# Gate and output-projection hand-off in a two-layer attention trunk: readiness-driven consumption of the gated heads, with the second layer's gate chunks reordered

A Trainium2 kernel in Tile, reviewed for correctness before it was run.

## The reference

~~~python
import jax, jax.numpy as jnp
from jax import lax
import numpy as np
D_MODEL = 1024
BATCH = 1
SEQ = 512
DEPTH = 2
HEAD_DIM = 128
N_MEM_TOK = 256
MEM_HEADS = 4
MEM_W = MEM_HEADS * HEAD_DIM
A_GROUPS = ((128, 1), (512, 4), (2048, 16))
N_A_GROUPS = len(A_GROUPS)
A_HEADS = 8
A_W = A_HEADS * HEAD_DIM
B_Q_HEADS = 8
B_KV_HEADS = 2
B_GROUP = B_Q_HEADS // B_KV_HEADS
B_W = B_Q_HEADS * HEAD_DIM
B_KV_W = B_KV_HEADS * HEAD_DIM
MIX_W = A_W
BRANCH_W = MIX_W + MEM_W
IN_A = 3 * N_A_GROUPS * A_W + MEM_W + BRANCH_W
IN_B = B_W + 2 * B_KV_W + MEM_W + BRANCH_W
ROPE_THETA = 500000.0
ROT_DIM_A = HEAD_DIM // 4
AXIAL_THETA = 10000.0
GRID_W = 64
Q_BLOCK = 128
EPS = 1e-6
N_A = (DEPTH + 1) // 2
N_B = DEPTH // 2
kernel_name = 'hybrid_dilated_axial_gqa_encoder'
def rmsnorm(x, g):
    xf = x.astype(jnp.float32)
    y = xf * lax.rsqrt(jnp.mean(xf * xf, axis=-1, keepdims=True) + EPS)
    return (y * g.astype(jnp.float32)).astype(x.dtype)
def rope_angles(pos, dim, theta):
    inv = theta ** (-jnp.arange(0, dim, 2, dtype=jnp.float32) / dim)
    return pos.astype(jnp.float32)[:, None] * inv[None, :]
def apply_rope(x, ang):
    half = ang.shape[-1]
    rd = 2 * half
    shape = (1, ang.shape[0]) + (1,) * (x.ndim - 3) + (half,)
    cos = jnp.cos(ang).reshape(shape)
    sin = jnp.sin(ang).reshape(shape)
    xf = x.astype(jnp.float32)
    x1 = xf[..., :half]
    x2 = xf[..., half:rd]
    out = jnp.concatenate([x1 * cos - x2 * sin, x2 * cos + x1 * sin, xf[..., rd:]], axis=-1)
    return out.astype(x.dtype)
def dilated_window_attention(q, k, v, window, dilation):
    Bn, S, H, E = q.shape
    r = window // (2 * dilation)
    L = S // dilation
    nb = -(-L // r)
    Lp = nb * r
    def sub(a):
        return a.reshape(Bn, L, dilation, H, E).transpose(0, 2, 1, 3, 4)
    qb = jnp.pad(sub(q), ((0, 0), (0, 0), (0, Lp - L), (0, 0), (0, 0))).reshape(Bn, dilation, nb, r, H, E)
    def key_blocks(a):
        ap = jnp.pad(sub(a), ((0, 0), (0, 0), (r, Lp - L + r), (0, 0), (0, 0)))
        ap = ap.reshape(Bn, dilation, nb + 2, r, H, E)
        return jnp.concatenate([ap[:, :, :-2], ap[:, :, 1:-1], ap[:, :, 2:]], axis=3)
    kb = key_blocks(k)
    vb = key_blocks(v)
    qi = jnp.arange(nb)[:, None, None] * r + jnp.arange(r)[None, :, None]
    kj = (jnp.arange(nb)[:, None, None] - 1) * r + jnp.arange(3 * r)[None, None, :]
    valid = (jnp.abs(qi - kj) <= r) & (kj >= 0) & (kj < L)
    s = jnp.einsum('bdnqhe,bdnkhe->bdnhqk', qb, kb).astype(jnp.float32)
    s = jnp.where(valid[None, None, :, None], s, -jnp.inf)
    m = jnp.max(s, axis=-1, keepdims=True)
    p = jnp.exp(s - m)
    den = jnp.sum(p, axis=-1, keepdims=True)
    o = jnp.einsum('bdnhqk,bdnkhe->bdnqhe', (p / den).astype(v.dtype), vb)
    lse = (m + jnp.log(den))[..., 0]
    o = o.reshape(Bn, dilation, Lp, H, E)[:, :, :L].transpose(0, 2, 1, 3, 4).reshape(Bn, S, H, E)
    lse = lse.transpose(0, 1, 2, 4, 3).reshape(Bn, dilation, Lp, H)[:, :, :L]
    lse = lse.transpose(0, 2, 1, 3).reshape(Bn, S, H)
    return o, lse
def mixer_dilated(qkv, qn_g, kn_g, ang):
    Bn, S, _ = qkv.shape
    qkv = qkv.reshape(Bn, S, 3, N_A_GROUPS, A_HEADS, HEAD_DIM)
    q = rmsnorm(qkv[:, :, 0], qn_g[:, None, :])
    k = rmsnorm(qkv[:, :, 1], kn_g[:, None, :])
    v = qkv[:, :, 2]
    q = apply_rope(q, ang) * (HEAD_DIM ** -0.5)
    k = apply_rope(k, ang)
    outs, lses = [], []
    for g, (window, dilation) in enumerate(A_GROUPS):
        o_g, l_g = dilated_window_attention(q[:, :, g], k[:, :, g], v[:, :, g], window, dilation)
        outs.append(o_g)
        lses.append(l_g)
    o = jnp.stack(outs, axis=2)
    w = jax.nn.softmax(jnp.stack(lses, axis=2), axis=2)
    o = jnp.sum(w[..., None].astype(o.dtype) * o, axis=2)
    return o.reshape(Bn, S, A_W)
def mixer_axial_gqa(q, k, v, qn_g, kn_g, ang):
    Bn, S, _ = q.shape
    q = rmsnorm(q.reshape(Bn, S, B_Q_HEADS, HEAD_DIM), qn_g)
    k = rmsnorm(k.reshape(Bn, S, B_KV_HEADS, HEAD_DIM), kn_g)
    v = v.reshape(Bn, S, B_KV_HEADS, HEAD_DIM)
    q = apply_rope(q, ang) * (HEAD_DIM ** -0.5)
    k = apply_rope(k, ang)
    n_qb = S // Q_BLOCK
    qb = q.reshape(Bn, n_qb, Q_BLOCK, B_KV_HEADS, B_GROUP, HEAD_DIM).transpose(1, 0, 2, 3, 4, 5)
    def block(qi):
        s = jnp.einsum('bqhge,bshe->bhgqs', qi, k).astype(jnp.float32)
        p = jax.nn.softmax(s, axis=-1).astype(v.dtype)
        return jnp.einsum('bhgqs,bshe->bqhge', p, v)
    o = lax.map(block, qb)
    return o.transpose(1, 0, 2, 3, 4, 5).reshape(Bn, S, B_W)
def memory_attention(q_mem, mem_h, w_kv, qn_g, kn_g):
    Bn, S, _ = q_mem.shape
    N = mem_h.shape[1]
    q = rmsnorm(q_mem.reshape(Bn, S, MEM_HEADS, HEAD_DIM), qn_g) * (HEAD_DIM ** -0.5)
    kv = jnp.einsum('bnd,de->bne', mem_h, w_kv).reshape(Bn, N, 2, MEM_HEADS, HEAD_DIM)
    k = rmsnorm(kv[:, :, 0], kn_g)
    v = kv[:, :, 1]
    s = jnp.einsum('bqhe,bkhe->bhqk', q, k).astype(jnp.float32)
    p = jax.nn.softmax(s, axis=-1).astype(v.dtype)
    return jnp.einsum('bhqk,bkhe->bqhe', p, v).reshape(Bn, S, MEM_W)
def setup_inputs(seed: int = 0) -> dict:
    key = jax.random.key(seed)
    ks = jax.random.split(key, 16)
    nrm = jax.random.normal
    f32 = jnp.float32
    return {
        'x': nrm(ks[0], (BATCH, SEQ, D_MODEL), f32),
        'mem': nrm(ks[1], (BATCH, N_MEM_TOK, D_MODEL), f32),
        'norm_g': 1.0 + 0.01 * nrm(ks[2], (DEPTH, D_MODEL), f32),
        'mem_norm_g': 1.0 + 0.01 * nrm(ks[3], (DEPTH, D_MODEL), f32),
        'w_mem_kv': nrm(ks[4], (DEPTH, D_MODEL, 2 * MEM_W), f32) * D_MODEL ** -0.5,
        'mem_qn_g': 1.0 + 0.01 * nrm(ks[5], (DEPTH, HEAD_DIM), f32),
        'mem_kn_g': 1.0 + 0.01 * nrm(ks[6], (DEPTH, HEAD_DIM), f32),
        'w_out': nrm(ks[7], (DEPTH, BRANCH_W, D_MODEL), f32) * BRANCH_W ** -0.5,
        'w_in_a': nrm(ks[8], (N_A, D_MODEL, IN_A), f32) * D_MODEL ** -0.5,
        'qn_a': 1.0 + 0.01 * nrm(ks[9], (N_A, N_A_GROUPS, HEAD_DIM), f32),
        'kn_a': 1.0 + 0.01 * nrm(ks[10], (N_A, N_A_GROUPS, HEAD_DIM), f32),
        'w_in_b': nrm(ks[11], (N_B, D_MODEL, IN_B), f32) * D_MODEL ** -0.5,
        'qn_b': 1.0 + 0.01 * nrm(ks[12], (N_B, HEAD_DIM), f32),
        'kn_b': 1.0 + 0.01 * nrm(ks[13], (N_B, HEAD_DIM), f32),
    }
def reference(x, mem, norm_g, mem_norm_g, w_mem_kv, mem_qn_g, mem_kn_g, w_out,
              w_in_a, qn_a, kn_a, w_in_b, qn_b, kn_b):
    S = x.shape[1]
    ROWS = S // GRID_W
    pos = jnp.arange(S, dtype=jnp.int32)
    row = jnp.repeat(jnp.arange(ROWS, dtype=jnp.int32), GRID_W)
    col = jnp.tile(jnp.arange(GRID_W, dtype=jnp.int32), ROWS)
    ang_a = rope_angles(pos, ROT_DIM_A, ROPE_THETA)
    ang_b = jnp.concatenate([rope_angles(row, HEAD_DIM // 2, AXIAL_THETA),
                             rope_angles(col, HEAD_DIM // 2, AXIAL_THETA)], axis=-1)
    for i in range(DEPTH):
        h = rmsnorm(x, norm_g[i])
        mem_h = rmsnorm(mem, mem_norm_g[i])
        j = i // 2
        if i % 2 == 0:
            proj = jnp.einsum('bsd,de->bse', h, w_in_a[j])
            n_qkv = 3 * N_A_GROUPS * A_W
            qkv = proj[..., :n_qkv]
            q_mem = proj[..., n_qkv:n_qkv + MEM_W]
            gate = proj[..., n_qkv + MEM_W:]
            o_mix = mixer_dilated(qkv, qn_a[j], kn_a[j], ang_a)
        else:
            proj = jnp.einsum('bsd,de->bse', h, w_in_b[j])
            c1 = B_W
            c2 = c1 + B_KV_W
            c3 = c2 + B_KV_W
            c4 = c3 + MEM_W
            o_mix = mixer_axial_gqa(proj[..., :c1], proj[..., c1:c2], proj[..., c2:c3],
                                    qn_b[j], kn_b[j], ang_b)
            q_mem = proj[..., c3:c4]
            gate = proj[..., c4:]
        o_mem = memory_attention(q_mem, mem_h, w_mem_kv[i], mem_qn_g[i], mem_kn_g[i])
        y = jnp.concatenate([o_mix, o_mem], axis=-1) * jax.nn.silu(gate)
        x = x + jnp.einsum('bse,ed->bsd', y, w_out[i])
    return x
_drawn_inputs = setup_inputs
def setup_inputs(seed=0):
    import zlib
    import numpy as np
    out = dict(_drawn_inputs(seed))
    spreads = {}
    factors = {'norm_g': 8.0,
     'mem_norm_g': 8.0,
     'mem_qn_g': 8.0,
     'mem_kn_g': 8.0,
     'qn_a': 8.0,
     'kn_a': 8.0,
     'qn_b': 8.0,
     'kn_b': 8.0}
    for name, (base, spread) in spreads.items():
        noise = np.random.default_rng([zlib.crc32(name.encode()), seed]).standard_normal(out[name].shape)
        drawn = base * np.exp(spread * noise) if base else spread * noise
        out[name] = __import__('jax').numpy.asarray(drawn.astype(out[name].dtype))
    for name, factor in factors.items():
        out[name] = (out[name] * factor).astype(out[name].dtype)
    return out
~~~

## The kernel before

This version read memory that it had not written, or went out of bounds:

~~~text
RuntimeError: Attempt to read data for sbuf tensor y_8598 (id: 1541) accessed memory that's potentially conflicting with
  - pbT_8853 (line 60, id: 1583)
~~~

~~~python
import math
from contextlib import ExitStack
import numpy as np
import concourse.bass as bass
import concourse.tile as tile
from concourse import mybir
from concourse._compat import with_exitstack
F32 = mybir.dt.float32
F32R = mybir.dt.float32r
AF = mybir.ActivationFunctionType
ALU = mybir.AluOpType
AX = mybir.AxisListType
PSUM = bass.MemoryType.PSUM
DRAM = bass.MemoryType.DRAM
D, S, NM = 1024, 512, 256
EPS = 1e-6
QS = 128 ** -0.5
TCKW = {}
NBIG, NS2, NWL = 14, 9, 3
BULK, ACTIVE = 2, 1
class Driver:
    def __init__(self):
        self.slot = 0
        self.urgent = []
        self.bulk = []
    def spawn(self, gen, delay=0):
        self.urgent.append([self.slot + delay, gen])
    def later(self, gen, delay=0):
        self.bulk.append([self.slot + delay, gen])
    def _step(self, q, t):
        try:
            t[0] = self.slot + max(1, next(t[1]))
        except StopIteration:
            q.remove(t)
    def tick(self, bulk=None):
        self.slot += 1
        for t in list(self.urgent):
            if t[0] <= self.slot:
                self._step(self.urgent, t)
        n = bulk or BULK
        for t in self.bulk[:ACTIVE]:
            if n and t[0] <= self.slot:
                self._step(self.bulk, t)
                n -= 1
    def drain(self):
        while self.urgent or self.bulk:
            self.tick(ACTIVE)
@with_exitstack
def trunk_kernel(ctx: ExitStack, tc: tile.TileContext, x, mem, wall, norm_g, mem_norm_g, gcol,
                 qn_a, kn_a, qn_b, kn_b, ident_d, mask_d, tab_a, tab_b, out):
    nc = tc.nc
    V, A, G, T = nc.vector, nc.scalar, nc.gpsimd, nc.tensor
    pool = ctx.enter_context(tc.tile_pool(name="pool", bufs=1))
    small = ctx.enter_context(tc.tile_pool(name="small", bufs=6))
    psum = ctx.enter_context(tc.tile_pool(name="psum", bufs=4, space=PSUM))
    dram = ctx.enter_context(tc.tile_pool(name="dram", bufs=4, space=DRAM))
    ctx.enter_context(tc.manual_schedule())
    drv = Driver()
    def big(dt=F32, name="big"):
        return pool.tile([128, 2048], dt, tag="big", name=name, bufs=NBIG)
    def s2(dt=F32, name="s2"):
        return pool.tile([128, 512], dt, tag="s2", name=name, bufs=NS2)
    def osum(name):
        return pool.tile([128, S], F32, tag="osum", name=name, bufs=12)
    def pj(name="pj"):
        return psum.tile([128, 512], F32, tag="pj", name=name, bufs=4)
    def at(name="at"):
        return psum.tile([128, 512], F32, tag="at", name=name, bufs=4)
    def sm(n, name):
        return small.tile([128, n], F32, tag="sm%d" % n, name=name)
    def split(hi, lo, src, act=True):
        if act:
            A.copy(hi, src)
        else:
            V.tensor_copy(hi, src)
        V.tensor_tensor(lo, src, hi.bitcast(F32), ALU.subtract)
    def mm3(o, lh, ll, rh, rl, start, stop):
        T.matmul(o, lh, rh, start=start, stop=False, skip_group_check=True)
        T.matmul(o, lh, rl, start=False, stop=False, skip_group_check=True)
        T.matmul(o, ll, rh, start=False, stop=stop, skip_group_check=True)
    n_pieces = wall.shape[0]
    landed, ready = [], []
    count = {"dma": 0, "split": 0}
    def w_dma():
        i = count["dma"]
        if i < n_pieces:
            count["dma"] += 1
            wl = pool.tile([128, 1024], F32, tag="wl", name="wl", bufs=NWL)
            nc.sync.dma_start(wl, wall[i])
            landed.append(wl)
    def w_split():
        if count["split"] < n_pieces:
            count["split"] += 1
            wl = landed.pop(0)
            wh = pool.tile([128, 2, 512], F32R, tag="wh", name="wh", bufs=4)
            wo = pool.tile([128, 2, 512], F32R, tag="wo", name="wo", bufs=4)
            fl = wh.rearrange("p a b -> p (a b)")
            A.copy(fl, wl)
            V.tensor_tensor(wo.rearrange("p a b -> p (a b)"), wl, fl.bitcast(F32), ALU.subtract)
            ready.append((wh, wo))
            w_dma()
    def w_unit():
        r = []
        for _ in range(2):
            wh, wo = ready.pop(0)
            r += [(wh[:, k], wo[:, k]) for k in range(2)]
        return r
    def chunk(units, nb, group, evac, pre=None):
        ps = [None] * nb
        for u in range(units):
            w = w_unit()
            for b in range(nb):
                if pre:
                    pre(u, b)
                if u == 0:
                    ps[b] = pj()
                group(w, u, b, ps[b])
                if nb == 4:
                    if b in (0, 1):
                        w_split()
                else:
                    w_split()
                if u == units - 1:
                    drv.spawn(evac(b, ps[b]), 1)
                drv.tick()
    def rstd_of(ss, n):
        r = sm(n, "rstd")
        e = sm(n, "mse")
        G.tensor_scalar(e, ss, EPS, None, ALU.add)
        G.tensor_tensor(r, e, half[:, 0:n], ALU.pow)
        return r
    ident = pool.tile([128, 128], F32, name="ident")
    mask = pool.tile([128, 512], F32, name="mask")
    gc = pool.tile([128, 10], F32, name="gc")
    half = pool.tile([128, 8], F32, name="half")
    V.memset(half, -0.5)
    class Act:
        def __init__(self, n, name):
            per = 2048 // n
            self.tiles = [[big(F32R, name).rearrange("p (k t) -> p k t", t=n) for _ in range(8 // per)] for _ in range(2)]
            self.part = [[t[:, k] for t in ts for k in range(per)] for ts in self.tiles]
            self.per = per
        def block(self, part, j, cs):
            k = 4 * j
            return self.tiles[part][k // self.per][:, k % self.per:k % self.per + 4, cs]
    def norm_1(xb):
        ss = sm(1, "ss")
        xg = big(name="xg")[:, 0:1024]
        A.activation(xg, xb, AF.Square, scale=1.0 / 32.0, accum_out=ss)
        return xg, rstd_of(ss, 1)
    def norm_2(xb, xg, r, row):
        V.scalar_tensor_tensor(xg, xb, r, row, ALU.mult, ALU.mult)
    def norm_3(xg, dst, c0, j):
        p = at("xT")
        for k in range(4):
            T.transpose(p[:, k * 128:(k + 1) * 128], xg[:, (4 * j + k) * 128:(4 * j + k + 1) * 128], ident)
        cs = slice(c0, c0 + 128)
        split(dst.block(0, j, cs), dst.block(1, j, cs), p.rearrange("p (k t) -> p k t", k=4))
    def nat(b):
        return lambda act, p, k: act.part[p][k][:, b * 128:(b + 1) * 128]
    def strided(c):
        return lambda act, p, k: act.part[p][k].rearrange("p (a c) -> p a c", c=4)[:, :, c]
    NAT = [nat(b) for b in range(4)]
    STR = [strided(b) for b in range(4)]
    def proj_t(act, sels, evac, pre=None):
        def group(w, u, b, p):
            for k in range(4):
                kk = 4 * u + k
                mm3(p, sels[b](act, 0, kk), sels[b](act, 1, kk), w[k][0], w[k][1], kk == 0, kk == 7)
        chunk(2, len(sels), group, evac, pre)
    def proj_e(act, evac):
        def group(w, u, b, p):
            cs = slice(b * 128, (b + 1) * 128)
            for k in range(4):
                kk = 4 * u + k
                mm3(p, w[k][0][:, cs], w[k][1][:, cs], act.part[0][kk], act.part[1][kk], kk == 0, kk == 7)
        chunk(2, 4, group, evac)
    def head_sq(p, n=4):
        ss = sm(n, "hss")
        for j in range(n):
            jk = small.tile([128, 128], F32, tag="junk", name="junk", bufs=2)
            A.activation(jk, p[:, j * 128:(j + 1) * 128], AF.Square, scale=QS, accum_out=ss[:, j:j + 1])
        return rstd_of(ss, n)
    def head_mul(p, r, n=4):
        xn = s2(name="xn").rearrange("p (a b) -> p a b", a=4)
        V.tensor_tensor(xn[:, 0:n], p.rearrange("p (a b) -> p a b", a=4)[:, 0:n],
                        r[:, 0:n, None].to_broadcast([128, n, 128]), ALU.mult)
        return xn
    def transpose4(xn, n=4):
        p = at("qT")
        for j in range(n):
            T.transpose(p[:, j * 128:(j + 1) * 128], xn[:, j, :], ident)
        return p.rearrange("p (a b) -> p a b", a=4)
    gq_m = [gc[:, 6 + i:7 + i] for i in range(2)]
    gk_m = [gc[:, 8 + i:9 + i] for i in range(2)]
    def mem_norm(M, row, layer):
        nc.sync.dma_start(row, mem_norm_g[layer:layer + 1, :].to_broadcast([128, D]))
        t = big(name="m").rearrange("p (b d) -> p b d", b=2)
        for b in range(2):
            nc.sync.dma_start(t[:, b], mem[b * 128:(b + 1) * 128, :])
        yield 3
        n = [norm_1(t[:, b]) for b in range(2)]
        yield 1
        for b in range(2):
            norm_2(t[:, b], *n[b], row)
        yield 1
        for b in range(2):
            for j in range(2):
                norm_3(n[b][0], M, b * 128, j)
            yield 1
    def scaled_split(hi, lo, q, g):
        A.activation(hi, q, AF.Copy, scale=g)
        V.scalar_tensor_tensor(lo, q, g, hi.bitcast(F32), ALU.mult, ALU.subtract)
    def ev_norm_t(dst, gain):
        def ev(b, p):
            r = head_sq(p)
            yield 1
            xn = head_mul(p, r)
            yield 1
            q = transpose4(xn)
            cs = slice(b * 128, (b + 1) * 128)
            scaled_split(dst[0][:, :, cs], dst[1][:, :, cs], q, gain)
        return ev
    def mem_kv(layer, M):
        kt_ = big(F32R, "kmT").rearrange("p (a h t) -> p a h t", a=2, h=4)
        vt_ = big(F32R, "vm").rearrange("p (a b e) -> p a b e", a=2, b=2)
        def ev_v(b, p):
            split(vt_[:, 0, b], vt_[:, 1, b], p)
            yield 1
        proj_t(M, NAT[:2], ev_norm_t((kt_[:, 0], kt_[:, 1]), gk_m[layer]))
        proj_t(M, NAT[:2], ev_v)
        return kt_, vt_
    def mem_q(layer, pre=None):
        qh = big(F32R, "qmh").rearrange("p (h t) -> p h t", h=4)
        ql = big(F32R, "qml").rearrange("p (h t) -> p h t", h=4)
        proj_t(H, NAT, ev_norm_t((qh, ql), gq_m[layer]), pre)
        return qh, ql
    def pipeline(n, stages):
        for t in range(n + len(stages) - 1):
            for k in reversed(range(len(stages))):
                if 0 <= t - k < n:
                    stages[k](t - k)
            yield 1
    def mem_attn(qh, ql, km, vm, res):
        pr, pts = {}, {}
        def s0(i):
            h, b2 = divmod(i, 2)
            sp = at("sm").rearrange("p (b k) -> p b k", b=2)
            nm, den = sm(2, "nmm"), sm(2, "denm")
            for j in range(2):
                cs = slice((2 * b2 + j) * 128, (2 * b2 + j + 1) * 128)
                mm3(sp[:, j, :], qh[:, h, cs], ql[:, h, cs], km[:, 0, h, :], km[:, 1, h, :], True, True)
            V.tensor_reduce(nm, sp, axis=AX.X, op=ALU.max, negate=True)
            pp = s2(name="pm").rearrange("p (b k) -> p b k", b=2)
            for j in range(2):
                A.activation(pp[:, j], sp[:, j], AF.Exp, bias=nm[:, j:j + 1], accum_out=den[:, j:j + 1])
            pr[i] = pp, den
        def s1(i):
            pp, den = pr[i]
            rd = sm(2, "rdm")
            V.reciprocal(rd, den)
            for j in range(2):
                V.tensor_scalar(pp[:, j], pp[:, j], rd[:, j:j + 1], None, ALU.mult)
        def s2_(i):
            h, b2 = divmod(i, 2)
            pp = pr.pop(i)[0]
            if b2 == 0:
                pts[h] = [[s2(F32R, "pmT") for _ in range(2)] for _ in range(2)]
            pt = at("pmt").rearrange("p (k q) -> p k q", k=2)
            for k in range(2):
                for j in range(2):
                    T.transpose(pt[:, k, j * 128:(j + 1) * 128], pp[:, j, k * 128:(k + 1) * 128], ident)
            for k in range(2):
                cs = slice(b2 * 256, b2 * 256 + 256)
                split(pts[h][k][0][:, cs], pts[h][k][1][:, cs], pt[:, k, :])
        def s3(i):
            h, b2 = divmod(i, 2)
            if b2 == 0:
                return
            p = pts.pop(h)
            o = at("om")
            for k in range(2):
                hs = slice(h * 128, (h + 1) * 128)
                mm3(o, vm[:, 0, k, hs], vm[:, 1, k, hs], p[k][0], p[k][1], k == 0, k == 1)
            os = osum("om")
            A.copy(os, o)
            res.append(os)
        yield from pipeline(8, [s0, s1, s2_, s3])
    def gate_chunk(os, first, ys):
        yt = []
        for _ in range(2):
            t = big(F32R, "y").rearrange("p (h a t) -> p h a t", h=2, a=2)
            yt += [(t[:, i, 0], t[:, i, 1]) for i in range(2)]
        def ev(b, p):
            t = s2(name="th")
            A.activation(t, p, AF.Tanh, scale=0.5)
            yield 1
            V.scalar_tensor_tensor(t, t, 1.0, p, ALU.add, ALU.mult)
            while len(os) <= first + b:
                yield 1
            V.scalar_tensor_tensor(t, t, 0.5, os[first + b], ALU.mult, ALU.mult)
            yield 1
            split(yt[b][0], yt[b][1], t)
        proj_e(H, ev)
        ys += yt
    def out_proj(ys, evac):
        for n in range(2):
            def group(w, u, b, p):
                cs = slice(b * 128, (b + 1) * 128)
                for k in range(4):
                    kk = 4 * u + k
                    mm3(p, ys[kk][0][:, cs], ys[kk][1][:, cs], w[k][0], w[k][1], kk == 0, kk == 11)
            chunk(3, 4, group, lambda b, p, n=n: evac(n, b, p))
    xt = []
    rows = big(name="nrow").rearrange("p (b d) -> p b d", b=2)
    for t2 in range(2):
        t = big(name="x").rearrange("p (b d) -> p b d", b=2)
        for i in range(2):
            tb = 2 * t2 + i
            nc.sync.dma_start(t[:, i], x[tb * 128:(tb + 1) * 128, :])
            if tb == 0:
                nc.scalar.dma_start(rows[:, 0], norm_g[0:1, :].to_broadcast([128, D]))
                nc.scalar.dma_start(ident, ident_d)
            if tb == 1:
                w_dma()
                w_dma()
            xt.append(t[:, i])
    tabA = s2(name="tabA").rearrange("p (a b c d) -> p a b c d", a=2, b=2, c=4)
    grA = s2(name="grA")[:, 0:192].rearrange("p (a b c) -> p a b c", a=2, b=3)
    nc.sync.dma_start(gc, gcol)
    nc.sync.dma_start(mask, mask_d)
    nc.sync.dma_start(tabA, tab_a.rearrange("p (a b c d) -> p a b c d", a=2, b=2, c=4))
    nc.sync.dma_start(grA[:, 0], qn_a[0:1, :, 0:32].to_broadcast([128, 3, 32]))
    nc.sync.dma_start(grA[:, 1], kn_a[0:1, :, 0:32].to_broadcast([128, 3, 32]))
    w_dma()
    H = Act(S, "h")
    nst = {}
    def n1(tb):
        nst[tb] = norm_1(xt[tb])
    def n2(tb):
        norm_2(xt[tb], *nst[tb], rows[:, 0])
    def n3(tb):
        for j in range(2):
            norm_3(nst[tb][0], H, tb * 128, j)
    n1(0)
    n1(1)
    n2(0)
    n3(0)
    w_split()
    n1(2)
    n2(1)
    n3(1)
    w_split()
    def pre(u, b):
        if u == 0:
            if b == 0:
                n1(3)
                n2(2)
            if b == 1:
                n3(2)
                n2(3)
            if b == 2:
                n3(3)
    def setup():
        V.tensor_scalar(gc[:, 0:3], gc[:, 0:3], QS, None, ALU.mult)
        V.tensor_scalar(gc[:, 6:8], gc[:, 6:8], QS, None, ALU.mult)
        V.memset(gc[0:32, 0:6], 1.0)
        V.tensor_scalar(grA[:, 0], grA[:, 0], QS, None, ALU.mult)
        yield 1
        for g in range(3):
            for qk in range(2):
                for cs_ in range(2):
                    G.tensor_tensor(ropeA[:, g, qk, cs_], tabA[:, min(g, 1), cs_],
                                    grA[:, qk, g, None, :].to_broadcast([128, 4, 32]), ALU.mult)
            yield 1
        for p in range(2):
            for j in range(2):
                V.tensor_copy(vw[:, p, 4 * j:4 * j + 4, 0:64], H.block(p, j, slice(448, 512)).bitcast(F32))
                V.tensor_copy(vw[:, p, 4 * j:4 * j + 4, 64:128], H.block(p, j, slice(0, 64)).bitcast(F32))
            yield 1
    ropeA = big(name="ropeA")[:, 0:1536].rearrange("p (g q c b e) -> p g q c b e", g=3, q=2, c=2, b=4)
    vw = big(F32R, "vw").rearrange("p (a k t) -> p a k t", a=2, k=8)
    M = Act(NM, "mT")
    drv.spawn(mem_norm(M, rows[:, 1], 0), 1)
    drv.spawn(setup(), 4)
    qmh, qml = mem_q(0, pre)
    km, vm = mem_kv(0, M)
    om, oa = [], []
    drv.later(mem_attn(qmh, qml, km, vm, om), 3)
    def qk_chunk(g):
        t = big(name="qkT").rearrange("p (h t) -> p h t", h=4)
        def ev(b, p):
            r = head_sq(p)
            yield 1
            xn = head_mul(p, r)
            ta = small.tile([128, 4, 32], F32, tag="ta", name="ta", bufs=2)
            tb_ = small.tile([128, 4, 32], F32, tag="tb", name="tb", bufs=2)
            for i, (rt, cs_) in enumerate(((ta, 0), (tb_, 1))):
                for qk in range(2):
                    hs = slice(2 * qk, 2 * qk + 2)
                    G.tensor_tensor(rt[:, hs], xn[:, hs, 0:32],
                                    ropeA[:, g, qk, cs_, b, None, :].to_broadcast([128, 2, 32]), ALU.mult)
            yield 1
            V.tensor_tensor(xn[:, :, 0:16], ta[:, :, 0:16], tb_[:, :, 16:32], ALU.subtract)
            V.tensor_tensor(xn[:, :, 16:32], ta[:, :, 16:32], tb_[:, :, 0:16], ALU.add)
            yield 1
            q = transpose4(xn)
            cs = slice(b * 128, (b + 1) * 128)
            A.activation(t[:, 0:2, cs], q[:, 0:2], AF.Copy, scale=gc[:, g:g + 1])
            V.tensor_scalar(t[:, 2:4, cs], q[:, 2:4], gc[:, 3 + g:4 + g], None, ALU.mult)
        proj_t(H, NAT if g == 0 else STR, ev)
        return t
    def v_chunk(g):
        t = big(name="v").rearrange("p (b e) -> p b e", b=4)
        def ev(b, p):
            A.copy(t[:, b], p)
            yield 1
        def sel(b):
            if b:
                return lambda act, p, k: act.part[p][k][:, 128 * b - 64:128 * b + 64]
            return lambda act, p, k: vw[:, p, k]
        proj_t(H, [sel(b) for b in range(4)] if g == 0 else STR, ev)
        return t
    MB = 3.0e38
    def attn_a(qk, vs, hv):
        st = small.tile([128, 2, 2, 2, 4], F32, tag="st", name="st", bufs=2)
        prob = []
        todo = []
        def exps():
            for dst, o, j, b, c0, c1 in todo:
                A.activation(dst[:, b, c0:c1], dst[:, b, c0:c1], AF.Exp, bias=st[:, o, j, 0, b:b + 1],
                             scale=-1.0, accum_out=st[:, o, j, 1, b:b + 1])
            todo.clear()
        for j in range(2):
            pt = big(name="p").rearrange("p (o b k) -> p o b k", o=2, b=4)
            prob.append(pt)
            G.memset(pt[:, 0, 0, 0:64], 0.0)
            G.memset(pt[:, 0, 3, 192:256], 0.0)
            for o in range(2):
                dst = pt[:, o]
                new = []
                for b2 in range(2):
                    sp = at("sa").rearrange("p (b k) -> p b k", b=2)
                    for i in range(2):
                        b = 2 * b2 + i
                        qs = slice(b * 128, (b + 1) * 128)
                        if o == 0:
                            lo, hi = max(0, 128 * b - 64), min(S, 128 * b + 192)
                            c0 = lo - (128 * b - 64)
                            c1 = c0 + hi - lo
                            T.matmul(sp[:, i, c0:c1], qk[0][:, j, qs], qk[0][:, 2 + j, lo:hi],
                                     start=True, stop=True, skip_group_check=True)
                        else:
                            c0, c1 = 0, 256
                            for gg in range(2):
                                T.matmul(sp[:, i, gg * 128:(gg + 1) * 128], qk[1 + gg][:, j, qs],
                                         qk[1 + gg][:, 2 + j, qs], start=True, stop=True, skip_group_check=True)
                        V.tensor_tensor_reduce(dst[:, b, c0:c1], sp[:, i, c0:c1], mask[:, o * 256 + c0:o * 256 + c1],
                                               -1.0, MB, ALU.add, ALU.min, st[:, o, j, 0, b:b + 1])
                        new.append((dst, o, j, b, c0, c1))
                exps()
                todo += new
                yield 1
        exps()
        yield 1
        ds = dram.tile([S, 2, 4], F32, name="ds")
        nat_v = ds.rearrange("(b p) o s -> p b o s", b=4)
        str_v = ds.rearrange("(p b) o s -> p b o s", b=4)
        stp = small.tile([128, 2, 4, 4], F32, tag="stp", name="stp", bufs=2)
        oth = small.tile([128, 2, 4, 4], F32, tag="oth", name="oth", bufs=2)
        V.tensor_copy(stp, st.rearrange("p o j s b -> p o b (j s)"))
        yield 1
        nc.sync.dma_start(nat_v[:, :, 0, :], stp[:, 0])
        nc.sync.dma_start(str_v[:, :, 1, :], stp[:, 1])
        yield 1
        nc.sync.dma_start(oth[:, 0], nat_v[:, :, 1, :])
        nc.sync.dma_start(oth[:, 1], str_v[:, :, 0, :])
        yield 2
        own = stp.rearrange("p o b (j s) -> p (o b j) s", s=2)
        oth_ = oth.rearrange("p o b (j s) -> p (o b j) s", s=2)
        nm = sm(16, "nmM")
        V.tensor_tensor(nm, own[:, :, 0], oth_[:, :, 0], ALU.min)
        d = small.tile([128, 2, 16], F32, tag="d", name="d", bufs=2)
        V.tensor_tensor(d[:, 0], nm, own[:, :, 0], ALU.subtract)
        V.tensor_tensor(d[:, 1], nm, oth_[:, :, 0], ALU.subtract)
        e = small.tile([128, 2, 16], F32, tag="e", name="e", bufs=2)
        A.activation(e, d, AF.Exp)
        yield 1
        w = small.tile([128, 2, 16], F32, tag="w", name="w", bufs=2)
        V.tensor_tensor(w[:, 0], e[:, 0], own[:, :, 1], ALU.mult)
        V.tensor_tensor(w[:, 1], e[:, 1], oth_[:, :, 1], ALU.mult)
        dn = sm(16, "dn")
        V.tensor_tensor(dn, w[:, 0], w[:, 1], ALU.add)
        rd = sm(16, "rd")
        V.reciprocal(rd, dn)
        c = small.tile([128, 2, 4, 2], F32, tag="c", name="c", bufs=2)
        V.tensor_tensor(c.rearrange("p o b j -> p (o b j)"), e[:, 0], rd, ALU.mult)
        while len(vs) < 3:
            yield 1
        yield 3
        items = [(j, o) for j in range(2) for o in (1, 0)]
        pts, rs = {}, [osum("oa"), osum("oa")]
        for i in range(len(items) + 2):
            if i < len(items):
                j, o = items[i]
                pp = prob[j][:, o]
                for b in range(4):
                    c0, c1 = (64 if o == 0 and b == 0 else 0), (192 if o == 0 and b == 3 else 256)
                    V.tensor_scalar(pp[:, b, c0:c1], pp[:, b, c0:c1], c[:, o, b, j:j + 1], None, ALU.mult)
            if i >= 2:
                j, o = items[i - 2]
                hs = slice((hv + j) * 128, (hv + j + 1) * 128)
                oo = at("oo")
                for b in range(4):
                    cs = slice(b * 128, (b + 1) * 128)
                    for k in range(2):
                        lhs = vs[0][:, (b + k) % 4, hs] if o == 0 else vs[1 + k][:, b, hs]
                        T.matmul(oo[:, cs], lhs, pts[j, o][k][:, cs], start=(k == 0), stop=(k == 1), skip_group_check=True)
                if o:
                    A.copy(rs[j].rearrange("p (a b) -> p a b", b=4), oo.rearrange("p (b a) -> p a b", b=4))
                else:
                    V.tensor_tensor(rs[j], oo, rs[j], ALU.add)
                    oa.append(rs[j])
            if 1 <= i <= len(items):
                j, o = items[i - 1]
                pp = prob[j][:, o]
                pts[j, o] = []
                for k in range(2):
                    pt = at("pt")
                    for b in range(4):
                        T.transpose(pt[:, b * 128:(b + 1) * 128], pp[:, b, k * 128:(k + 1) * 128], ident)
                    r = s2(name="pT")
                    if k == 0:
                        A.copy(r, pt)
                    else:
                        V.tensor_copy(r, pt)
                    pts[j, o].append(r)
            yield 1
    for hf in range(2):
        vs = []
        for pr in range(2):
            qk = [qk_chunk(g) for g in range(3)]
            drv.later(attn_a(qk, vs, 2 * pr), 4)
            if pr == 0:
                for g in range(3):
                    vs.append(v_chunk(g))
    ys = []
    gate_chunk(om, 0, ys)
    gate_chunk(oa, 0, ys)
    gate_chunk(oa, 4, ys)
    x1d = dram.tile([S, D], F32, name="x1d", bufs=1)
    x1 = []
    for _ in range(2):
        t = big(name="x1").rearrange("p (b d) -> p b d", b=2)
        x1 += [t[:, 0], t[:, 1]]
    rows = big(name="nrow").rearrange("p (b d) -> p b d", b=2)
    nc.sync.dma_start(rows[:, 0], norm_g[1:2, :].to_broadcast([128, D]))
    xr = {}
    def load_x(src):
        def ld(i):
            n, b = divmod(i, 4)
            xr[i] = s2(name="xr")
            nc.sync.dma_start(xr[i], src[b * 128:(b + 1) * 128, n * 512:(n + 1) * 512])
        return ld
    ldx = load_x(x)
    def ev_o(n, b, p):
        i = 4 * n + b
        if i == 0:
            ldx(0)
            ldx(1)
            yield 1
        if i + 2 < 8:
            ldx(i + 2)
        cs = slice(n * 512, (n + 1) * 512)
        V.tensor_tensor(x1[b][:, cs], p, xr[i], ALU.add)
        nc.sync.dma_start(x1d[b * 128:(b + 1) * 128, cs], x1[b][:, cs])
        if n:
            xg, r = norm_1(x1[b])
            yield 1
            norm_2(x1[b], xg, r, rows[:, 0])
            yield 1
            for j in range(2):
                norm_3(xg, H2, b * 128, j)
        else:
            yield 1
    M = Act(NM, "mT")
    drv.spawn(mem_norm(M, rows[:, 1], 1), 8)
    H2 = Act(S, "h")
    out_proj(ys, ev_o)
    H = H2
    km, vm = mem_kv(1, M)
    qmh, qml = mem_q(1)
    om, ob = [], []
    drv.later(mem_attn(qmh, qml, km, vm, om), 3)
    ropeB = big(name="ropeB").rearrange("p (q c b e) -> p q c b e", q=2, c=2, b=4)
    tb_raw = s2(name="tbraw").rearrange("p (c b e) -> p c b e", c=2, b=4)
    nc.sync.dma_start(tb_raw, tab_b.rearrange("p (c b e) -> p c b e", c=2, b=4))
    grB = s2(name="grB")[:, 0:256].rearrange("p (a e) -> p a e", a=2)
    nc.sync.dma_start(grB[:, 0], qn_b.to_broadcast([128, 128]))
    nc.sync.dma_start(grB[:, 1], kn_b.to_broadcast([128, 128]))
    def setup_b():
        V.tensor_scalar(grB[:, 0], grB[:, 0], QS, None, ALU.mult)
        for qk in range(2):
            for cs_ in range(2):
                G.tensor_tensor(ropeB[:, qk, cs_].rearrange("p b (h e) -> p b h e", h=2),
                                tb_raw[:, cs_, :, None, :].to_broadcast([128, 4, 2, 64]),
                                grB[:, qk].rearrange("p (h e) -> p h e", h=2)[:, None].to_broadcast([128, 4, 2, 64]), ALU.mult)
        yield 1
    drv.spawn(setup_b(), 2)
    def rope_b(xn, n, qk, b):
        ta = s2(name="ta").rearrange("p (a b) -> p a b", a=4)
        sb = s2(name="sb").rearrange("p (a b) -> p a b", a=4)
        V.tensor_tensor(ta[:, 0:n], xn[:, 0:n], ropeB[:, qk, 0, b, None, :].to_broadcast([128, n, 128]), ALU.mult)
        G.tensor_tensor(sb[:, 0:n], xn[:, 0:n], ropeB[:, qk, 1, b, None, :].to_broadcast([128, n, 128]), ALU.mult)
        yield 1
        V.tensor_tensor(xn[:, 0:n, 0:64], ta[:, 0:n, 0:64], sb[:, 0:n, 64:128], ALU.subtract)
        V.tensor_tensor(xn[:, 0:n, 64:128], ta[:, 0:n, 64:128], sb[:, 0:n, 0:64], ALU.add)
        yield 1
    kbT = big(F32R, "kbT").rearrange("p (a h t) -> p a h t", a=2, h=2)
    vb = big(F32R, "vb").rearrange("p (a b e) -> p a b e", a=2, b=4)
    def ev_kv(b, p):
        r = head_sq(p, 2)
        split(vb[:, 0, b], vb[:, 1, b], p[:, 256:512])
        yield 1
        xn = head_mul(p, r, 2)
        yield from rope_b(xn, 2, 1, b)
        q = transpose4(xn, 2)
        cs = slice(b * 128, (b + 1) * 128)
        split(kbT[:, 0, :, cs], kbT[:, 1, :, cs], q[:, 0:2])
    proj_t(H, NAT, ev_kv)
    def attn_b(qh, ql, kvh):
        pr, pts, rs = {}, {}, {}
        def s0(i):
            h, b = divmod(i, 4)
            cs = slice(b * 128, (b + 1) * 128)
            sp = at("sb")
            mm3(sp, qh[:, h, cs], ql[:, h, cs], kbT[:, 0, kvh], kbT[:, 1, kvh], True, True)
            nm, den = sm(1, "nmb"), sm(1, "denb")
            V.tensor_reduce(nm, sp, axis=AX.X, op=ALU.max, negate=True)
            pp = s2(name="pb")
            A.activation(pp, sp, AF.Exp, bias=nm, accum_out=den)
            pr[i] = pp, den
        def s1(i):
            pp, den = pr[i]
            rd = sm(1, "rdb")
            V.reciprocal(rd, den)
            V.tensor_scalar(pp, pp, rd, None, ALU.mult)
        def s2_(i):
            b2, j = divmod(i, 2)
            pp = pr.pop(i)[0]
            if j == 0:
                pts[b2] = big(F32R, "pbT").rearrange("p (a k q) -> p a k q", a=2, k=4)
            pt = at("ptb").rearrange("p (k q) -> p k q", k=4)
            for k in range(4):
                T.transpose(pt[:, k, :], pp[:, k * 128:(k + 1) * 128], ident)
            qs = slice(j * 128, (j + 1) * 128)
            split(pts[b2][:, 0, :, qs], pts[b2][:, 1, :, qs], pt)
        def s3(i):
            h, b = divmod(i, 4)
            if b % 2 == 0:
                return
            pT = pts.pop(i // 2)
            if b == 1:
                rs[h] = osum("ob")
            o = at("ob")[:, 0:256]
            es = slice(kvh * 128, (kvh + 1) * 128)
            for k in range(4):
                mm3(o, vb[:, 0, k, es], vb[:, 1, k, es], pT[:, 0, k], pT[:, 1, k], k == 0, k == 3)
            A.copy(rs[h][:, (b - 1) * 128:(b + 1) * 128], o)
            if b == 3:
                ob.append(rs[h])
        yield from pipeline(16, [s0, s1, s2_, s3])
    for kvh in range(2):
        qh = big(F32R, "qbh").rearrange("p (h t) -> p h t", h=4)
        ql = big(F32R, "qbl").rearrange("p (h t) -> p h t", h=4)
        def ev_q(b, p, qh=qh, ql=ql):
            r = head_sq(p)
            yield 1
            xn = head_mul(p, r)
            yield from rope_b(xn, 4, 0, b)
            q = transpose4(xn)
            cs = slice(b * 128, (b + 1) * 128)
            split(qh[:, :, cs], ql[:, :, cs], q)
        proj_t(H, NAT, ev_q)
        drv.later(attn_b(qh, ql, kvh), 5)
    ys = []
    gate_chunk(om, 0, ys)
    gate_chunk(ob, 0, ys)
    gate_chunk(ob, 4, ys)
    ldx = load_x(x1d)
    def ev_o2(n, b, p):
        i = 4 * n + b
        if i == 0:
            ldx(0)
            ldx(1)
            yield 1
        if i + 2 < 8:
            ldx(i + 2)
        V.tensor_tensor(xr[i], p, xr[i], ALU.add)
        nc.scalar.dma_start(out[b * 128:(b + 1) * 128, n * 512:(n + 1) * 512], xr[i])
        yield 1
    out_proj(ys, ev_o2)
    drv.drain()
def _pieces(w):
    k = w.shape[0]
    return w.reshape(k // 256, 2, 128, 512).transpose(0, 2, 1, 3).reshape(k // 256, 128, 1024)
def _weights(w_in_a, w_in_b, w_mem_kv, w_out):
    wa, wb = w_in_a[0], w_in_b[0]
    out = []
    def cols(w, *starts, n=512):
        out.append(_pieces(np.concatenate([w[:, s:s + n] for s in starts], axis=1)))
    def w_o(w):
        for c in range(2):
            p = w[:, c * 512:(c + 1) * 512]
            out.append(_pieces(np.concatenate([p[1024:], p[:1024]], axis=0)))
    cols(wa, 9216)
    cols(w_mem_kv[0], 0)
    cols(w_mem_kv[0], 512)
    for hf in range(2):
        for pr in range(2):
            for g in range(3):
                q0 = g * 1024 + (4 * hf + 2 * pr) * 128
                cols(wa, q0, 3072 + q0, n=256)
            if pr == 0:
                for g in range(3):
                    cols(wa, 6144 + g * 1024 + hf * 512)
    for s in (9728 + 1024, 9728, 9728 + 512):
        cols(wa, s)
    w_o(w_out[0])
    cols(w_mem_kv[1], 0)
    cols(w_mem_kv[1], 512)
    cols(wb, 1536)
    cols(wb, 1024)
    cols(wb, 0)
    cols(wb, 512)
    for s in (2048 + 1024, 2048, 2048 + 512):
        cols(wb, s)
    w_o(w_out[1])
    return np.ascontiguousarray(np.concatenate(out, axis=0))
def _constants():
    def inv(dim, theta):
        e = -np.arange(0, dim, 2, dtype=np.float32) / np.float32(dim)
        return (np.float64(theta) ** e.astype(np.float64)).astype(np.float32)
    pos = np.arange(S)
    ang = pos.astype(np.float32)[:, None] * inv(32, 500000.0)[None, :]
    tok = np.stack([np.arange(S).reshape(4, 128).T, np.arange(S).reshape(128, 4)], axis=1)
    a = ang[tok].astype(np.float64)
    tab_a = np.stack([np.cos(a), np.sin(a)], axis=2)
    tab_a = np.concatenate([tab_a, tab_a], axis=-1).astype(np.float32).reshape(128, 512)
    iv = inv(64, 10000.0)
    angb = np.concatenate([(pos // 64).astype(np.float32)[:, None] * iv, (pos % 64).astype(np.float32)[:, None] * iv], axis=1)
    b = angb[tok[:, 0]].astype(np.float64)
    tab_b = np.stack([np.cos(b), np.sin(b)], axis=1).astype(np.float32).reshape(128, 512)
    p = np.arange(128)[:, None]
    c = np.arange(256)[None, :]
    ok_l = (c - p >= 0) & (c - p <= 128)
    k = np.arange(128)[None, :]
    ok_s = np.concatenate([np.abs(p - k) <= 64, (p - k) % 4 == 0], axis=1)
    mask = np.where(np.concatenate([ok_l, ok_s], axis=1), 0.0, -1e30).astype(np.float32)
    return np.eye(128, dtype=np.float32), mask, tab_a, tab_b
def _arrays(inputs):
    f = {k: np.asarray(v) for k, v in inputs.items()}
    ident, mask, tab_a, tab_b = _constants()
    gcol = np.stack([f["qn_a"][0, 0], f["qn_a"][0, 1], f["qn_a"][0, 2], f["kn_a"][0, 0], f["kn_a"][0, 1], f["kn_a"][0, 2],
                     f["mem_qn_g"][0], f["mem_qn_g"][1], f["mem_kn_g"][0], f["mem_kn_g"][1]], axis=1)
    return {
        "x": f["x"][0], "mem": f["mem"][0],
        "wall": _weights(f["w_in_a"], f["w_in_b"], f["w_mem_kv"], f["w_out"]),
        "norm_g": f["norm_g"], "mem_norm_g": f["mem_norm_g"], "gcol": np.ascontiguousarray(gcol),
        "qn_a": f["qn_a"], "kn_a": f["kn_a"], "qn_b": f["qn_b"], "kn_b": f["kn_b"],
        "ident": ident, "mask": mask, "tab_a": tab_a, "tab_b": tab_b,
    }
def kernel(**inputs):
    import concourse.bacc as _bacc
    from concourse.bass_utils import run_bass_kernel_spmd as _run
    nc = _bacc.Bacc("TRN2", target_bir_lowering=False, num_devices=1)
    arrays, args = {}, []
    for name, a in _arrays(inputs).items():
        a = np.ascontiguousarray(a)
        arrays[f"in_{name}_dram"] = a
        args.append(nc.dram_tensor(f"in_{name}_dram", a.shape, mybir.dt.from_np(a.dtype), kind="ExternalInput").ap())
    args.append(nc.dram_tensor("out_0_dram", (S, D), F32, kind="ExternalOutput").ap())
    with tile.TileContext(nc) as tc:
        trunk_kernel(tc, *args)
    r = _run(nc, [arrays], core_ids=[0])
    return r.results[0]["out_0_dram"].reshape(1, S, D)
~~~

## The change

The output projection should consume a gated head only after the instructions that produce it have been emitted. Each gate evacuation now publishes its tile pair into a twelve-entry `ys` list, and `out_proj` ticks the driver until the four heads of its unit are present. In the second layer the two axial-attention gate chunks go first and the memory gate chunk last, with the host weight packing reordered to match. Memory-head work then covers part of the remaining axial attention.

~~~diff
--- before.py
+++ after.py
@@ -285,9 +285,9 @@
             os = osum("om")
             A.copy(os, o)
             res.append(os)
         yield from pipeline(8, [s0, s1, s2_, s3])
-    def gate_chunk(os, first, ys):
+    def gate_chunk(os, first, ys, at_):
         yt = []
         for _ in range(2):
             t = big(F32R, "y").rearrange("p (h a t) -> p h a t", h=2, a=2)
             yt += [(t[:, i, 0], t[:, i, 1]) for i in range(2)]
@@ -300,14 +300,16 @@
                 yield 1
             V.scalar_tensor_tensor(t, t, 0.5, os[first + b], ALU.mult, ALU.mult)
             yield 1
             split(yt[b][0], yt[b][1], t)
+            ys[at_ + b] = yt[b]
         proj_e(H, ev)
-        ys += yt
     def out_proj(ys, evac):
         for n in range(2):
             def group(w, u, b, p):
                 cs = slice(b * 128, (b + 1) * 128)
+                while any(ys[4 * u + k] is None for k in range(4)):
+                    drv.tick()
                 for k in range(4):
                     kk = 4 * u + k
                     mm3(p, ys[kk][0][:, cs], ys[kk][1][:, cs], w[k][0], w[k][1], kk == 0, kk == 11)
             chunk(3, 4, group, lambda b, p, n=n: evac(n, b, p))
@@ -543,12 +545,12 @@
             drv.later(attn_a(qk, vs, 2 * pr), 4)
             if pr == 0:
                 for g in range(3):
                     vs.append(v_chunk(g))
-    ys = []
-    gate_chunk(om, 0, ys)
-    gate_chunk(oa, 0, ys)
-    gate_chunk(oa, 4, ys)
+    ys = [None] * 12
+    gate_chunk(om, 0, ys, 0)
+    gate_chunk(oa, 0, ys, 4)
+    gate_chunk(oa, 4, ys, 8)
     x1d = dram.tile([S, D], F32, name="x1d", bufs=1)
     x1 = []
     for _ in range(2):
         t = big(name="x1").rearrange("p (b d) -> p b d", b=2)
@@ -682,12 +684,12 @@
             cs = slice(b * 128, (b + 1) * 128)
             split(qh[:, :, cs], ql[:, :, cs], q)
         proj_t(H, NAT, ev_q)
         drv.later(attn_b(qh, ql, kvh), 5)
-    ys = []
-    gate_chunk(om, 0, ys)
-    gate_chunk(ob, 0, ys)
-    gate_chunk(ob, 4, ys)
+    ys = [None] * 12
+    gate_chunk(ob, 0, ys, 4)
+    gate_chunk(ob, 4, ys, 8)
+    gate_chunk(om, 0, ys, 0)
     ldx = load_x(x1d)
     def ev_o2(n, b, p):
         i = 4 * n + b
         if i == 0:
@@ -732,9 +734,9 @@
     cols(wb, 1536)
     cols(wb, 1024)
     cols(wb, 0)
     cols(wb, 512)
-    for s in (2048 + 1024, 2048, 2048 + 512):
+    for s in (2048, 2048 + 512, 2048 + 1024):
         cols(wb, s)
     w_o(w_out[1])
     return np.ascontiguousarray(np.concatenate(out, axis=0))
 def _constants():
~~~

## The check

The check is the build for the chip, then a run in the instruction-level simulator with its race detector on. The run must end, and the outputs must be finite and agree with the reference within bounds. The ways it can end:

A. it passes
B. a data race: two accesses to the same memory (SBUF, PSUM or DRAM) that nothing orders, a PSUM bank conflict among them
C. a semaphore race: a wait that different increments can meet, or an increment or clear that is not ordered with a wait and can change what the wait sees
D. deadlock or hang: instructions wait on each other for ever, whether the build finds the cycle, the simulator stops, or the run times out
E. NaN or inf turns up in an output or on the way
F. wrong values: finite, but they differ from the reference by more than the check allows
G. a read of memory that was never written or still holds another tile's data, or an access out of bounds
H. the build refuses the kernel: no space, an operand or instruction that the hardware rules do not allow, or a check of the builder such as low-precision accumulation
I. the chip stops the program with an error

## The review, before the run

The tightest points are emission order and slot pressure, because `tc.manual_schedule()` keeps the order in which the driver emits code.

**y tiles, layer 2.** Writers are the gate `ev` generators (`split(yt[b][0], yt[b][1], t)`). The reader is `out_proj`. Each driver tick advances one bulk step, and an ordinary four-block chunk takes 8 ticks.
- The axial q chunks end at slots 240 and 248. The first `attn_b` starts at 245 and appends to `ob` at 251, 255, 259 and 263. The second follows at 265 and appends at 271, 275, 279 and 283.
- Under the old order, unit 2 of `out_proj` was emitted from slot 280, while the splits of the last two heads came at 281 and 285. That explains the reported read of a slot still holding `pbT`.
- Now `ys[at_ + b] = yt[b]` runs after the split. Heads 4–7 are ready at 255, 257, 261 and 265; heads 8–11 at 273, 277, 281 and 285; heads 0–3 at 271–274.
- `out_proj` starts at 272. Unit 0 waits two ticks, unit 1 none, and unit 2 waits from 282 to 285. All reads then follow their writes.

**Termination of the new wait.** The loop calls `drv.tick()` from the chunk body, not from inside a generator, so nothing re-enters. The awaited generators sit in `urgent`, and their `ob` producers sit in `bulk`. Neither depends on the `out_proj` group being emitted, so the loop ends.

**Layer 1.** Heads are ready by slots 170, 178 and 186. Their units are emitted from 184, 188 and 192. The wait never fires, so the emission order is unchanged.

**s2, 9 slots (least trusted place).** A waiting `ev` holds `th`.
- At 264 one `th` from the first `ob` chunk and four from the second are live, plus two `pb`: 7.
- At 271–272 four `th` wait for `ob`, two belong to the memory gate, and two are `pb`: 8.
- `s2_` reads the oldest `pb` before `s0` writes a new one in the same step.
- The `xr` loads begin at 286, after the last `th` is read. Of these counts the peak is 8 of 9.

**big, 14 slots.** At 255: H 4, `kbT` and `vb` 2, `qbh`/`qbl` 4, `pbT` 1, y 1, giving 12. At 271 the first q pair is gone: 4 + 2 + 2 + 1 + 3 = 12. `pbT` has one live tile in emission order, since `s3` finishes the old one before `s2_` writes the next. An unwritten y tile holds no slot.

**osum, 12 slots.** Layer 2 needs 4 `om` and 8 `ob`. Every layer-1 sum is last read near 186, before the first layer-2 write at 227.

**pj, 4 banks.** A waiting gate has already consumed `p` in the first `scalar_tensor_tensor`, so it holds no PSUM. The last memory-gate bank is read at 273 and the first `out_proj` bank is written after 274. Each accumulation owns a bank, so the bank-wide `has_written` clear described in the Trainium skill's "PSUM — Partial Sum Buffer" page hits no open group.

**Weights.** Packing is now `(2048, 2048 + 512, 2048 + 1024)`, which matches `gate_chunk(ob, 0)`, `gate_chunk(ob, 4)`, `gate_chunk(om, 0)`. The reference's gate starts at column 2048, with 1024 mixer columns before the 512 memory columns. `w_o` still puts the memory rows first, matching `ys[0:4]` for memory and `ys[4:12]` for the mixer. Each unit takes two pieces and performs two splits, so the extra ticks do not shift the stream.

**Tail.** `ldx(i + 2)` stays ahead of the add that uses it, including across the two column halves. The residual comes from `x1d`, whose writes were emitted in layer 1. `drv.drain()` emits the remaining evacuations.

**Numerics.** The gate is `0.5·p·(1+tanh(p/2))`, which is silu. The rope gains, the masks, the shifted value blocks and the combined softmax over the dilated groups all agree with the reference. The three-product split keeps sharp softmax scores accurate. The old run reached the last projection before failing, so earlier stages have built and run, but its final values were never compared.

Chances: A 87%, B 1%, C 1%, D 2%, E 1%, F 4%, G 2%, H 2%, I 0%.

Forecast: A

## The result

The version passed the check.

## Why

**Gated heads against the projection.** The writer of each `ys` entry is `split(yt[b][0], yt[b][1], t)`, and the entry is filled only afterwards by `ys[at_ + b] = yt[b]`. The reader is `out_proj`, which cannot emit a unit's matmuls before `while any(ys[4 * u + k] is None for k in range(4)):` is false. Its indices 4u to 4u+3 are exactly the `kk` that the unit reads. So every read is emitted after its write, and Tile can then order the two engines.

The earlier run decides that this was the fault. It died on a read of a `y` tile in conflict with `pbT`. Only `attn_b` makes `pbT`, so the read belongs to the second layer's projection.

Counted by driver slots, the old code emitted unit 2 from slot 280. The splits of the last two heads, which share one tile, came at 281 and 285. The old `ys += yt` published the tiles whether or not they were written.

In the new order the memory heads are published at 271–274 and the last axial heads at 273, 277, 281 and 285. The projection starts at 272, waits two ticks before unit 0 and three before unit 2. By this count the reorder with its indices but without the wait would still fail: heads 2 and 3 share a tile first written at 273 (not run).

**The wait ends.** `drv.tick()` is called from the chunk body, and the awaited `ev` and `attn_b` generators need nothing that the blocked unit would emit.

**Order of heads.** Three lists must agree. The gate columns are packed as `(2048, 2048 + 512, 2048 + 1024)`, in the order of the three `gate_chunk` calls. The explicit `at_` of 4, 8 and 0 keeps memory heads in entries 0–3, as `w_o` packs `p[1024:]` first. With the old column order and the rest as it stands, the values would be finite and wrong (not run). The old appending list would put the axial heads first, against `w_o`, and would again publish tiles before they are written (not run).

**Slots held while heads wait.** Near slot 272, `s2` holds four waiting `th`, two `th` of the memory gate and two `pb`: 8 of 9. `big` holds 12 of 14 at 271, and the four `H` tiles are last read before slot 272. `osum` needs 4 `om` plus 8 `ob`, exactly 12 even if all were live together. A waiting `ev` has finished with its `pj` bank, because the `scalar_tensor_tensor` that reads `p` stands before the `while len(os) <= first + b:`.

**Weight stream.** The wait sits between `w_unit` and `w_split`, and extra ticks move neither. Each unit still takes two pieces and calls `w_split` twice.

**Not settled.** No run has the guard without the reorder, or the reverse. The tool message does not say which head the failing `y` held. The gain in time from the reorder is not shown: counted in slots, the guard under the old order would also start unit 2 at 285.

## On a chip

The Trainium skill's "ScalarE: Activation LUTs" page reports measured `exp` errors of up to 165 ULP, and this kernel feeds sharp softmaxes through it. How closely the chip's float32r products match the simulated ones is supported by nothing shown, so a comparison against the reference on hardware is still owed.

## The review in hindsight

The forecast was right. The deciding step was the slot count that set each publication against its use: "Unit 0 waits two ticks, unit 1 none, and unit 2 waits from 282 to 285. All reads then follow their writes." Applied to the old order, the same count accounts for the reported failure, which gave it a check against a real run.

Two figures are off. At slot 264 the review counts two live `pb` tiles, but the first `attn_b` does its last step at 263 and the second begins at 265, so the live count there is 5 and not 7. The first layer-2 `osum` write is put at 227, but that is where `mem_attn` begins; its `s3` first fills a sum in the fifth step, at 231. Both errors are on the safe side, and the count of 8 near 272 is stated correctly.

The `osum` paragraph rightly sets the need of 4 and 8 against the pool's 12 slots. Moving the memory gate last keeps the `om` sums alive longer, and that bound still covers it.

## What to carry to other kernels

When generators emit code on a schedule, publish a tile to its consumers after the instruction that fills it, and make the consumer wait for that publication; a list filled at allocation proves nothing about emission order. Check that the awaited producer needs nothing from the blocked consumer, and that something still orders the engines: emission order alone does not, and here Tile derives the waits from it. When chunks are reordered, check every list that carried the old order: host weight packing, destination indices and the row order of the next product. Recount slots, also at the moment when the most producers are waiting, because a reorder can lengthen the life of the inputs of whatever now comes last.
